# A change to a kernel

A Trainium2 kernel in raw Bass for eight cores. Each change is traced through the code before it is run; then its result is given, and at the end why.

## The inputs

From the reference program:

~~~python
D_MODEL = 2048
BATCH = 4
SEQ = 2048
DEPTH = 1
DEC_BATCH = 128
DEC_SEQ = 4
D_A = D_MODEL // 2
D_B = D_MODEL - D_A
DK = 128
H_A = D_A // DK
DV = D_A // H_A
CONV_W = 3
N_META = 16
CHUNK = 64
D_FF = -(-8 * D_MODEL // (3 * 256)) * 256
ALPHA = (2 * DEPTH) ** 0.25
BETA = (8 * DEPTH) ** -0.25
LN_EPS = 1e-5
RMS_EPS = 1e-6
N_IN = 2 * H_A * DK + 2 * H_A * DV + 3 * D_B
def setup_inputs(seed: int = 0) -> dict:
    key = jax.random.key(seed)
    ks = jax.random.split(key, 24)
    nrm = lambda i, shape: jax.random.normal(ks[i], shape, jnp.float32)
    col_scale = jnp.concatenate([
        jnp.ones((2 * H_A * DK,)),
        jnp.full((H_A * DV,), BETA),
        jnp.ones((H_A * DV + 2 * D_B,)),
        jnp.full((D_B,), BETA),
    ]).astype(jnp.float32)
    return {
        "x_prompt": nrm(0, (BATCH, SEQ, D_MODEL)),
        "x_sample": nrm(1, (DEC_BATCH, DEC_SEQ, D_MODEL)),
        "state_hgrn": 0.5 * nrm(2, (DEPTH, DEC_BATCH, H_A, DK, DV)),
        "state_conv": nrm(3, (DEPTH, DEC_BATCH, CONV_W - 1, D_B)),
        "meta_tokens": nrm(4, (N_META, D_MODEL)),
        "ln0_g": 1.0 + 0.02 * nrm(5, (D_MODEL,)),
        "ln0_b": 0.02 * nrm(6, (D_MODEL,)),
        "w_in": nrm(7, (DEPTH, D_MODEL, N_IN)) * D_MODEL ** -0.5 * col_scale,
        "b_f": 0.1 * nrm(8, (DEPTH, H_A * DK)),
        "lb_param": 0.1 * nrm(9, (DEPTH + 1, H_A * DK)),
        "gnorm_g": 1.0 + 0.02 * nrm(10, (DEPTH, H_A * DV)),
        "conv_w": nrm(11, (DEPTH, CONV_W, D_B)) * CONV_W ** -0.5,
        "w_o": nrm(12, (DEPTH, D_MODEL, D_MODEL)) * D_MODEL ** -0.5 * BETA,
        "ln1_g": 1.0 + 0.02 * nrm(13, (DEPTH, D_MODEL)),
        "ln1_b": 0.02 * nrm(14, (DEPTH, D_MODEL)),
        "w_gate": nrm(15, (DEPTH, D_MODEL, D_FF)) * D_MODEL ** -0.5,
        "w_up": nrm(16, (DEPTH, D_MODEL, D_FF)) * D_MODEL ** -0.5,
        "w_down": nrm(17, (DEPTH, D_FF, D_MODEL)) * D_FF ** -0.5 * BETA,
        "ln2_g": 1.0 + 0.02 * nrm(18, (DEPTH, D_MODEL)),
        "ln2_b": 0.02 * nrm(19, (DEPTH, D_MODEL)),
    }
~~~

## The kernel

This version passes the check below. Parts that the changes do not touch are left out, as marked.

~~~python
import os
import numpy as np
from contextlib import ExitStack
import concourse.bass as bass
import concourse.mybir as mybir
from concourse.bass_utils import run_bass_kernel_spmd
F32 = mybir.dt.float32
BF16 = mybir.dt.bfloat16
AF = mybir.ActivationFunctionType
ALU = mybir.AluOpType
D = 2048
KC = 16
NH = 8
# ... lines 14 to 58 left out
def own_blocks(i):
    if i == 0:
        return [("z", 0), ("q", 0), ("g", 0)]
    if i == NH:
        return [("c", NH - 1), ("x", NH - 1), ("b", NH - 1)]
    return [("z", i), ("c", i - 1), ("x", i - 1), ("g", i), ("q", i), ("b", i - 1)]
OWN_ORDER = [blk for i in range(NH + 1) for blk in own_blocks(i)]
# ... lines 66 to 68 left out
def prev_step(i, kind, gi):
    if i == 0:
        return None
    return (PREV_LAST if i == NH else PREV_STEP).get((kind, gi))
def head_steps(i, kind, gi):
    if i == 0:
        return range(5) if (kind, gi) == ("g", 2) else []
    return [HEAD_STEP[(kind, gi)]] if (kind, gi) in HEAD_STEP and i < NH else []
# ... lines 77 to 124 left out
def weight_units():
# ... lines 126 to 128 left out
    for h in range(NH):
        units.append(("col", 128, "w_in", 1024 + 128 * h))
    for kind, j in OWN_ORDER:
# ... lines 132 to 134 left out
    for kind, g, u in FFN_STEPS:
# ... lines 136 to 149 left out
U_OWN = U_ZP + NH
# ... lines 151 to 182 left out
def build_nc():
    nc = bass.Bass("TRN2", target_bir_lowering=False)
    def din(name, shape):
        return nc.dram_tensor(name, shape, F32, kind="ExternalInput").ap()
    def dout(name, shape):
        return nc.dram_tensor(name, shape, F32, kind="ExternalOutput").ap()
    xo = din("xo", [1024, D]); xs = din("xs", [66, D]); xp = din("xp", [TP, D])
    sh = din("sh", [16, NH, 128, 128]); scin_d = din("sc", [32, 1024])
# ... lines 191 to 197 left out
    s_p = dout("s_p", [NH, 128, 128]); s_s = dout("s_s", [16, NH, 128, 128])
# ... lines 199 to 201 left out
    with es:
# ... lines 203 to 211 left out
        Sf = sb("Sf", [128, NH, 128], F32)
        Sb = sb("Sb", [128, NH, 128], BF16)
# ... lines 214 to 219 left out
        lp = sb("lp", [128, 2, NH], F32)
        Go = sb("Go", [128, NH, 9], F32); Gp = sb("Gp", [128, NH, 9], F32)
        gl = sb("gl", [128, 2, 9], F32); lg8 = sb("lg8", [128, NH], F32)
        C2s = sb("C2s", [128, NH, 16], F32)
# ... lines 224 to 265 left out
        Sin3 = [misc[:, 1024 * i:1024 * (i + 1)].rearrange("p (h v) -> p h v", h=NH) for i in range(4)]
        Sf_flat = Sf[:].rearrange("p h v -> p (h v)")
        hb = [words(16384, 1024).bitcast(BF16), Sf_flat.bitcast(BF16)]
        km3 = Sf_flat[:, 0:512].bitcast(BF16).rearrange("p (h k) -> p h k", h=NH)
        ks_all = mask_pre[:, 0:1024].rearrange("p (h k) -> p h k", h=NH)
# ... lines 271 to 302 left out
        heads = range(NH)
        hg = [(h, g) for h in range(NH) for g in range(3)]
# ... lines 305 to 320 left out
        ps_S = sig("ps_S", [(h, c) for h in range(NH) for c in range(9)])
# ... lines 322 to 334 left out
        a_kv = sig("a_kv", [(h, r) for h in range(NH) for r in range(2)])
        a_S = sig("a_S", [(h, c) for h in range(NH) for c in range(8)])
        a_sc = sig("a_sc", [(h, r) for h in range(NH) for r in range(2)]); a_fin = sig("a_fin", heads)
# ... lines 338 to 360 left out
        for h in range(NH):
# ... lines 362 to 368 left out
        for kind, g, half in FFN_STEPS:
# ... lines 370 to 382 left out
        def tensor_program(e):
# ... lines 384 to 429 left out
            def pre_hook(s):
                kv, tr = pre_pieces(s)
                for h, r in kv:
                    pre_kv(h, r)
                for h, r in tr:
                    pre_T(h, r)
# ... lines 436 to 543 left out
            for h in range(NH):
                w_wait(e, U_ZP + h)
                wv = unit_view(U_ZP + h)
                for gi, (c0, c1) in enumerate(PRE3):
# ... lines 548 to 554 left out
                    pre_hook(s)
            for i in range(NH + 1):
                for nb, (kind, j) in enumerate(own_blocks(i)):
# ... lines 558 to 561 left out
                    for gi, (c0, c1) in enumerate(OWN3):
# ... lines 563 to 571 left out
                        if i == 0:
                            pre_hook(24 + 3 * nb + gi)
# ... lines 574 to 614 left out
            def samp_kv(j):
# ... lines 616 to 620 left out
                for h in range(NH):
# ... lines 622 to 694 left out
        def scalar_program(e):
# ... lines 696 to 756 left out
            def pre_hook(s):
                for h, r in pre_pieces(s)[1]:
                    pre_copy(h, r)
# ... lines 760 to 790 left out
                else:
                    e.wait_ge(a_out.sem, a_out.at[(h - 2, 2)])
                act(g2[h % 2][:, c0:c1], ps[:, gi, 0:c1 - c0], AF.Silu).then_inc(g_si.sem)
            def c_copy(j, gi):
                c0, c1 = OWN3[gi]
                e.wait_ge(c_fm.sem, c_fm.at[(j, gi)])
                if j > 0:
                    e.wait_ge(x_u.sem, x_u.at[(j - 1, 2)])
                act(ct[:, c0:c1], ps[:, gi, 0:c1 - c0], AF.Copy).then_inc(c_ev.sem)
            def u_last(j):
                e.wait_ge(x_t0.sem, x_t0.at[j])
                act(ulast[:, j, :], U[:, 1024:1026], AF.Copy)
                act(ulast_s[:, j, :].rearrange("p (s t) -> p s t", t=2), Us[:, :, 4:6], AF.Copy).then_inc(x_ul.sem)
            def keys_copy(h, r):
                e.wait_ge(a_T.sem, a_T.at[(h, r)])
                if r < 2:
                    if h > 0:
                        e.wait_ge(a_kv.sem, a_kv.at[(h - 1, r)])
                    else:
                        e.wait_ge(ps_kv.sem, ps_kv.at[(7, 2)])
                    ins = act(katok[r].rearrange("p c k -> p (c k)"), psb[:, 3, 0:512], AF.Copy)
                else:
                    ins = act(ks_all[:64, h, :], psb[:64, 3, 0:128], AF.Copy)
                ins.then_inc(a_gk.sem)
            def head_step(h, n):
                if n < 2:
                    keys_copy(h, n)
                elif n == 3:
                    keys_copy(h, 2)
            def square(h, r):
                ncol = 512 if r < 2 else 64
                bank = 6 + r if r < 2 else 5
                e.wait_ge(a_o.sem, a_o.at[(h, r)])
                if r == 2:
                    e.wait_ge(a_r.sem, a_r.at[(h, 0)])
                elif h > 0:
                    e.wait_ge(a_r.sem, a_r.at[(h - 1, 2)])
                act(gsq[r % 2][:, 0:ncol], ps[:, bank, 0:ncol], AF.Square).then_inc(a_sq.sem)
            def rms(h, r):
                ncol = 512 if r < 2 else 64
                e.wait_ge(a_r.sem, a_r.at[(h, r)])
                if r > 0:
                    e.wait_ge(a_on.sem, a_on.at[(h, r - 1)])
                elif h > 0:
                    e.wait_ge(a_on.sem, a_on.at[(h - 1, 2)])
                act(grs[:, 0:ncol], ps[:, 4, 0:ncol], AF.Ln, scale=1.0 / 128.0, bias=RMS_EPS).then_inc(a_lg.sem)
                e.wait_ge(a_lg.sem, a_lg.at[(h, r)])
                act(grs[:, 0:ncol], grs[:, 0:ncol], AF.Exp, scale=-0.5).then_inc(a_rs.sem)
            def prev_head(h, n):
                if n == 2:
                    square(h, 0)
                elif n == 3:
                    square(h, 1)
                elif n == 4:
                    rms(h, 0)
                elif n == 5:
                    square(h, 2)
                elif n >= 6:
                    rms(h, n - 5)
            e.dma_start(out=cst[:], in_=consts_d).then_inc(ld_cst, 16)
            r0 = 0
            for src, n in ((b_f.rearrange("(h p) -> h p", p=128), 8), (gnorm_g.rearrange("(h p) -> h p", p=128), 8),
                           (conv_w.rearrange("i (j p) -> (i j) p", p=128), 24), (lb_param.rearrange("r (h p) -> (r h) p", p=128), 16)):
                e.dma_start(out=vecs[r0:r0 + n, :], in_=src).then_inc(ld_vec, 16)
                r0 += n
            e.dma_start(out=scin, in_=scin_d).then_inc(ld_sc, 16)
            e.wait_ge(lb_d, 1)
            act(oml, oml, AF.Sigmoid).then_inc(lb_a)
            e.wait_ge(sct_t, 1)
            act(scT.rearrange("p j s -> p (j s)"), ps[:, 0, 0:256], AF.Copy).then_inc(sct_a)
            ln0_norm(0)
            ln0_norm(1)
            for t in range(NLN + 4):
                if t + 2 < NLN:
                    ln0_norm(t + 2)
                if t < NLN:
                    ln0_evac(t)
                for n in v_step(t - 1):
                    v_evac(n)
            e.wait_ge(cols_d, 1)
# ... lines 871 to 885 stand in the diff
                        elif kind == "c":
                            c_copy(j, gi)
                        elif kind == "g" and not (i == 0 and gi == 0):
                            if i == 0 and gi == 1:
                                g_silu(0, 0)
                            g_silu(j, gi)
                        elif kind == "q":
                            q_silu(j, gi)
                        if kind == "z" and gi == 2:
                            z_log(j)
                        n = prev_step(i, kind, gi)
                        if n is not None:
                            prev_head(i - 1, n)
                        if (i > 0 and (kind, gi) == ("c", 0) and i < NH) or (i == 0 and (kind, gi) == ("z", 2)):
                            z_exp(i)
                        if kind == "x" and gi == 2:
                            u_last(j)
                        for n in head_steps(i, kind, gi):
                            head_step(i, n)
            for t, (c0, R) in enumerate(OWN_TILES):
                e.wait_ge(ld_r[t], 16)
                act(resid[t][:R], resid[t][:R], AF.Identity, scale=mvs[:R, t, 0:1], bias=mvs[:R, t, 1:2]).then_inc(r_n.sem)
            def ln1_evac(t):
                c0, R = OWN_TILES[t]
                b0 = 4 + 2 * (t % 2)
                e.wait_ge(n_T.sem, n_T.at[t])
                for i in range(2):
                    ins = act(hT[:, 8 * i:8 * i + 8, c0:c0 + R],
                              psb[:, b0 + i, :].rearrange("p (k t) -> p k t", t=128)[:, :, 0:R], AF.Copy)
                ins.then_inc(n_ea.sem)
            for t in range(9):
                q, R = t % 4, OWN_TILES[t][1]
                rstd(sm_[q], mv_[q], R, n_mv, n_lg, n_rs, t)
                e.wait_ge(n_rs.sem, n_rs.at[t])
                act(sm_[q][:R, 1:2], sm_[q][:R, 3:4], AF.Copy, scale=sm_[q][:R, 0:1]).then_inc(n_nb.sem)
                e.wait_ge(n_nb.sem, n_nb.at[t])
                act(resid[t][:R], resid[t][:R], AF.Identity, scale=sm_[q][:R, 0:1], bias=sm_[q][:R, 1:2]).then_inc(n_xn.sem)
                if t >= 4:
                    ln1_evac(t - 4)
            def silu_gate(m):
                c0, c1 = H_GROUPS[gu_block(m % 6)[0]]
                n = c1 - c0
                e.wait_ge(f_gu.sem, f_gu.at[m])
                if m >= 2:
                    e.wait_ge(f_ac.sem, f_ac.at[m - 2])
                act(sgt[m % 2][:, 0:n], ps[:, 0 if m % 2 == 0 else 2, 0:n], AF.Silu).then_inc(f_sg.sem)
            for m in range(12 * NFG):
                silu_gate(m)
                if m < 2:
                    ln1_evac(5 + 2 * m)
                    ln1_evac(6 + 2 * m)
                if m == 7:
                    e.wait_ge(f_t1, 1)
                    act(cout2, ps[:2, 6:8, :].rearrange("p b c -> p (b c)"), AF.Copy).then_inc(f_c1)
                elif m == 9:
                    e.wait_ge(f_t2, 1)
                    e.wait_ge(st_c, 16)
                    act(cout, ps[:32, 6:8, :].rearrange("p b c -> p (b c)"), AF.Copy).then_inc(f_c2)
            for t in range(9):
                q, R = t % 4, OWN_TILES[t][1]
                rstd(sm_[q], mv_[q], R, y_mv, y_lg, y_rs, t)
                e.wait_ge(y_rs.sem, y_rs.at[t])
                act(sm_[q][:R, 1:2], sm_[q][:R, 3:4], AF.Copy, scale=sm_[q][:R, 0:1]).then_inc(y_nb.sem)
                e.wait_ge(y_nb.sem, y_nb.at[t])
                for a0, a1 in LN2_PARTS[t]:
                    act(resid[t][:R, a0:a1], resid[t][:R, a0:a1], AF.Identity,
                        scale=sm_[q][:R, 0:1], bias=sm_[q][:R, 1:2]).then_inc(y_xn.sem)
        def vector_program(e):
            def tensor(out, in0, in1, op):
                return e.tensor_tensor(out=out, in0=in0, in1=in1, op=op)
            def scalar(out, in0, s1, op0, s2=None, op1=None):
                if op1 is None:
                    return e.tensor_scalar(out=out, in0=in0, scalar1=s1, scalar2=None, op0=op0)
                return e.tensor_scalar(out=out, in0=in0, scalar1=s1, scalar2=s2, op0=op0, op1=op1)
            def fused(out, in0, s, in1, op0, op1):
                return e.scalar_tensor_tensor(out=out, in0=in0, scalar=s, in1=in1, op0=op0, op1=op1)
            def ln0_stats(t):
                q, R = t % 4, LN_ROWS[t]
                e.wait_ge(ld_x[t % 3], 16 * (t // 3 + 1))
                for i in range(4):
# ... lines 966 to 995 left out
            def pre_keys(h):
                e.wait_ge(pz_e.sem, pz_e.at[h])
                if h >= 2:
                    e.wait_ge(ps_t.sem, ps_t.at[(h - 2, 2)])
                fused(kap[h % 2][:, 0:16], sgp[h % 2][:, 0:16], oml[:, h:h + 1], bp[h % 2][:, 0:16], ALU.mult, ALU.mult)
                fused(kap[h % 2][:, 16:TP], sgp[h % 2][:, 16:TP], omlf[:, h:h + 1], bp[h % 2][:, 16:TP],
                      ALU.mult, ALU.mult).then_inc(pz_ka.sem)
# ... lines 1003 to 1014 left out
            def pre_hook(s):
                for h, r in pre_pieces(s)[0]:
                    pre_state(h, r)
# ... lines 1018 to 1080 left out
            def head_out(h, r):
                ncol = 512 if r < 2 else 64
                bank = 6 + r if r < 2 else 5
                t0 = OC + 512 * r if r < 2 else SC
                e.wait_ge(a_rs.sem, a_rs.at[(h, r)])
                if (h, r) != (0, 0):
                    e.wait_ge(a_out.sem, a_out.at[(h, r - 1) if r > 0 else (h - 1, 2)])
                tensor(gon[:, 0:ncol], ps[:, bank, 0:ncol], grs[:, 0:ncol], ALU.mult).then_inc(a_on.sem)
                e.wait_ge(a_on.sem, a_on.at[(h, r)])
                e.wait_ge(g_si.sem, g_si.at[(h, 2)])
                fused(aT[:, h, t0:t0 + ncol], gon[:, 0:ncol], gn[:, h:h + 1], g2[h % 2][:, t0:t0 + ncol],
                      ALU.mult, ALU.mult).then_inc(a_out.sem)
            def prev_head(h, n):
                if n < 2:
                    mask(h, n)
                elif n == 3:
                    mask(h, 2)
                elif n == 4:
                    head_out(h, 0)
                elif n >= 6:
                    head_out(h, n - 5)
            def conv_in(j, gi):
                c0, c1 = OWN3[gi]
                c1p = min(c1, SC)
                e.wait_ge(x_fm.sem, x_fm.at[(j, gi)])
                if gi == 0:
                    e.wait_ge(c_ev.sem, c_ev.at[(j, 2)])
                    if j > 0:
                        e.wait_ge(x_ul.sem, x_ul.at[j - 1])
                ins = tensor(U[:, c0:c1p], ps[:, gi, 0:c1p - c0], ct[:, c0:c1p], ALU.mult)
                if gi == 2:
                    ins = tensor(Us[:, :, 2:6], ps[:, 2, SC - c0:TO - c0].rearrange("p (s t) -> p s t", t=4),
                                 ct[:, SC:TO].rearrange("p (s t) -> p s t", t=4), ALU.mult)
                ins.then_inc(x_u.sem)
            def conv_taps(j):
                cvs = cv[:, 1024:1088].rearrange("p (s t) -> p s t", t=4)
                e.tensor_copy(out=Us[:, :, 0:2], in_=scT[:, j, :].rearrange("p (s t) -> p s t", t=2)).then_inc(x_t0.sem)
                e.wait_ge(x_t0.sem, x_t0.at[j])
                e.wait_ge(x_u.sem, x_u.at[(j, 2)])
                if j > 0:
                    e.wait_ge(b_y.sem, b_y.at[(j - 1, 2)])
                scalar(cv[:, 0:1024], U[:, 2:1026], cw[:, j, 2:3], ALU.mult).then_inc(x_t1.sem)
                e.wait_ge(x_t1.sem, x_t1.at[j])
                fused(cv[:, 0:1024], U[:, 1:1025], cw[:, j, 1:2], cv[:, 0:1024], ALU.mult, ALU.add).then_inc(x_t2.sem)
                scalar(cvs, Us[:, :, 2:6], cw[:, j, 2:3], ALU.mult).then_inc(x_s0.sem)
                e.wait_ge(x_t2.sem, x_t2.at[j])
                fused(cv[:, 0:1024], U[:, 0:1024], cw[:, j, 0:1], cv[:, 0:1024], ALU.mult, ALU.add)
                e.wait_ge(x_s0.sem, x_s0.at[j])
                fused(cvs, Us[:, :, 1:5], cw[:, j, 1:2], cvs, ALU.mult, ALU.add).then_inc(x_s1.sem)
                e.wait_ge(x_s1.sem, x_s1.at[j])
                fused(cvs, Us[:, :, 0:4], cw[:, j, 0:1], cvs, ALU.mult, ALU.add).then_inc(x_cv.sem)
            def conv_out(j, gi):
                c0, c1 = OWN3[gi]
                a, b = max(c0, OC), min(c1, SC)
                e.wait_ge(b_fm.sem, b_fm.at[(j, gi)])
                e.wait_ge(x_cv.sem, x_cv.at[j])
                ins = tensor(aT[:, 8 + j, a:b], ps[:, gi, a - c0:b - c0], cv[:, a - 2:b - 2], ALU.mult)
                if gi == 2:
                    ins = tensor(aT[:, 8 + j, SC:SC + 64], ps[:, 2, SC - c0:TO - c0], cv[:, 1024:1088], ALU.mult)
                ins.then_inc(b_y.sem)
            e.wait_ge(vec_t, 1)
            e.tensor_copy(out=bfr, in_=ps[:, 1, 0:8])
            e.tensor_copy(out=gn, in_=ps[:, 1, 8:16])
            for i in range(3):
                e.tensor_copy(out=cw[:, :, i], in_=ps[:, 1, 16 + 8 * i:24 + 8 * i])
            e.tensor_copy(out=lp[:].rearrange("p r h -> p (r h)"), in_=ps[:, 1, 40:56]).then_inc(vec_c)
            e.wait_ge(ld_cst, 16)
            e.tensor_copy(out=identb[:], in_=ident)
            e.wait_ge(vec_c, 1)
            scalar(bfneg, bfr, -1.0, ALU.mult)
            tensor(oml, lp[:, 1, :], lp[:, 0, :], ALU.subtract).then_inc(lb_d)
            e.wait_ge(lb_a, 1)
            scalar(omlf, oml, flag, ALU.mult).then_inc(omlf_d)
            scalar(noml, oml, -1.0, ALU.mult)
            e.wait_ge(omlf_d, 1)
            scalar(nomlf, omlf, -1.0, ALU.mult).then_inc(cols_d)
            ln0_stats(0)
            for t in range(1, NLN):
                ln0_stats(t)
                ln0_gain(t - 1)
# ... lines 1161 to 1180 stand in the diff
                                conv_taps(j)
                        elif kind == "b":
                            conv_out(j, gi)
                        if i > 0 and kind == "c" and gi == 1 and i < NH:
                            z_keys(i)
# ... lines 1186 to 1192 stand in the diff
                        if kind == "q" and gi == 2:
                            q_scale(i)
                        for n in head_steps(i, kind, gi):
                            head_step(i, n)
            def wo_add(m):
                n, t = m // 9, m % 9
                R = OWN_TILES[t][1]
                rs = resid[t][:R, 512 * n:512 * (n + 1)]
                e.wait_ge(wo_fm.sem, wo_fm.at[m])
                if n == 0:
                    e.wait_ge(r_b.sem, r_b.at[t])
                tensor(rs, rs, ps[:R, wo_bank(m), :], ALU.add).then_inc(wo_ad.sem)
            def wo_stats(m):
                n, t = m // 9, m % 9
                R = OWN_TILES[t][1]
                e.wait_ge(wo_ad.sem, wo_ad.at[m])
                return e.bn_stats(out=stn[:R, t, n, :], in_=resid[t][:R, 512 * n:512 * (n + 1)])
            def ln1_gain(t):
                R = OWN_TILES[t][1]
                e.wait_ge(n_xn.sem, n_xn.at[t])
                tensor(resid[t][:R], resid[t][:R], lnA[:R], ALU.mult).then_inc(n_g.sem)
            e.wait_ge(ld_B, 32)
            scalar(lnB, lnB, ALPHA, ALU.mult).then_inc(ln_sc)
            e.wait_ge(ld_A, 32)
            for t, (c0, R) in enumerate(OWN_TILES):
                rt = resid[t]
                e.wait_ge(r_n.sem, r_n.at[t])
                tensor(rt[:R], rt[:R], lnA[:R], ALU.mult).then_inc(r_g.sem)
                if t >= 3:
                    wo_add(t - 3)
            for m in range(6, 27):
                wo_add(m)
                wo_stats(m - 6)
            for m in range(21, 27):
                wo_stats(m)
            e.wait_ge(ld_A, 48)
            for t, (c0, R) in enumerate(OWN_TILES):
# ... lines 1230 to 1241 stand in the diff
                if j > 0:
                    e.wait_ge(u_kv.sem, u_kv.at[j - 1])
                scalar(km3[:64], ks_all[:64, :, :], sel[:64, j:j + 1], ALU.mult).then_inc(u_km.sem)
                e.wait_ge(ld_s3[sl], 16 * (j // 4 + 1))
                tensor(Sin3[sl], Sin3[sl], C2s[:, :, j:j + 1].broadcast_to([128, NH, 128]), ALU.mult).then_inc(u_de.sem)
            def samp_add(j):
                sl = j % 4
                e.wait_ge(u_kv.sem, u_kv.at[j])
                e.wait_ge(u_de.sem, u_de.at[j])
                tensor(Sin3[sl], Sin3[sl], ps[:, 6:8, :].rearrange("p b (h v) -> p (b h) v", v=128), ALU.add).then_inc(u_S.sem)
            def gate_up(g, u):
                for x in range(6):
                    gi, bb = gu_block(x)
                    c0, c1 = H_GROUPS[gi]
                    m = 12 * g + 6 * u + x
                    e.wait_ge(f_sg.sem, f_sg.at[m])
                    if x == 0 and u == 0 and g >= 2:
                        e.wait_ge(f_dn.sem, f_dn.at[dn_first(g - 2) + 35])
                    tensor(actT[g % 2][:, 2 * u + bb, c0:c1], sgt[m % 2][:, 0:c1 - c0], ps[:, 2 * (m % 2) + 1, 0:c1 - c0],
                           ALU.mult).then_inc(f_ac.sem)
                    if m + 1 in SAMP_STEPS:
                        if m + 1 == SAMP_STEPS[0]:
                            e.wait_ge(n_T.sem, n_T.at[8])
                        samp_scale(SAMP_STEPS.index(m + 1))
                    if m in SAMP_STEPS:
                        samp_add(SAMP_STEPS.index(m))
            def add_down(m, n, t):
                R = OWN_TILES[t][1]
                rs = resid[t][:R, 512 * n:512 * (n + 1)]
                e.wait_ge(f_dn.sem, f_dn.at[m])
                if m < 36:
                    e.wait_ge(n_bf.sem, n_bf.at[t])
                    fused(rs, rs, ALPHA, ps[:R, dn_bank(m), :], ALU.mult, ALU.add).then_inc(f_ad.sem)
                else:
                    tensor(rs, rs, ps[:R, dn_bank(m), :], ALU.add).then_inc(f_ad.sem)
            def ln2_stats(m, n, t):
                R = OWN_TILES[t][1]
                e.wait_ge(f_ad.sem, f_ad.at[m])
                return e.bn_stats(out=stt_[t % 4][:R, n, :], in_=resid[t][:R, n * 512:(n + 1) * 512])
            def ln2_gain(t):
                R = OWN_TILES[t][1]
                for i, (a0, a1) in enumerate(LN2_PARTS[t]):
                    e.wait_ge(y_xn.sem, y_xn.at[t + i])
                    tensor(resid[t][:R, a0:a1], resid[t][:R, a0:a1], lnA[:R, a0:a1], ALU.mult).then_inc(y_g.sem)
            def down(g):
                if g > 0:
                    e.wait_ge(f_ad.sem, f_ad.at[dn_first(g) - 1])
                for x in range(36):
                    n, t = dn_tile(x, False)
                    add_down(dn_first(g) + x, n, t)
            def down_last():
                first = dn_first(NFG - 1)
                e.wait_ge(f_ad.sem, f_ad.at[first - 1])
                e.wait_ge(ld_A, 64)
                for t in range(9):
                    q, R, m = t % 4, OWN_TILES[t][1], first + 4 * t
                    add_down(m, 0, t)
                    for n in range(1, 4):
# ... lines 1300 to 1311 stand in the diff
                    e.wait_ge(y_g.sem, y_g.at[8 + i])
                    tensor(resid[8][:64, a0:a1], resid[8][:64, a0:a1], lnB[:64, a0:a1], ALU.add).then_inc(y_bl.sem)
            for kind, g, u in FFN_STEPS:
                if kind == "gu":
                    gate_up(g, u)
                elif g < NFG - 1:
                    down(g)
                else:
                    down_last()
        def gpsimd_program(e):
            def load_units(a, b):
                for u in range(a, b):
                    kind, width, name, o = UNITS[u]
                    for last in UNIT_USES[u][1]:
                        done, key = unit_done[last]
                        e.wait_ge(done.sem, done.at[key])
                    if kind == "pair":
                        for i, name in enumerate(("w_gate", "w_up")):
                            e.dma_start(out=unit_view(u)[:, i], in_=mats[name][:, o:o + width].rearrange("(k p) c -> p k c", p=128)
                                        ).then_inc(w_ld[unit_slot(u)], 16)
                        continue
                    src = mats[name][:, o:o + width] if kind == "col" else mats[name][o:o + 256, :]
                    e.dma_start(out=unit_view(u), in_=src.rearrange("(k p) c -> p k c", p=128)).then_inc(w_ld[unit_slot(u)], 16)
            def ln1_bias(t):
                R = OWN_TILES[t][1]
                e.wait_ge(n_g.sem, n_g.at[t])
                if t == 1:
                    e.wait_ge(st_sp, 16)
                if t >= 2:
                    e.wait_ge(n_T.sem, n_T.at[t - 2])
                e.tensor_tensor(out=hb[t % 2][:R], in0=resid[t][:R], in1=lnB[:R], op=ALU.add).then_inc(n_b.sem)
            def ln1_resid(t):
                R = OWN_TILES[t][1]
                e.tensor_tensor(out=resid[t][:R], in0=resid[t][:R], in1=lnB[:R], op=ALU.add).then_inc(n_bf.sem)
            def ln0_bias(t):
                R = LN_ROWS[t]
                e.wait_ge(ln_g.sem, ln_g.at[t])
                if t == 0:
                    e.wait_ge(ld_B, 16)
                if t >= 2:
                    e.wait_ge(ln_T.sem, ln_T.at[t - 2])
                e.tensor_tensor(out=hb0[t % 2][:R], in0=xst[t % 3][:R], in1=lnB[:R], op=ALU.add).then_inc(ln_b.sem)
            def load_states(h):
                if h >= 2:
                    e.wait_ge(a_o.sem, a_o.at[(h - 2, 2)])
                e.dma_start(out=S0b[h % 2], in_=sh[:, h].rearrange("j k v -> k j v")).then_inc(ld_si[h % 2], 16)
            load_units(0, U_ZP + 1)
            e.memset(mask_own[:], 1.0).then_inc(masks)
            e.memset(mask_pre[:], 1.0).then_inc(masks)
            e.wait_ge(masks, 2)
            e.memset(mask_own[:, OC:OC + 1024].rearrange("p (c t) -> p c t", t=128)[:, :, 0:1], 0.0)
            e.memset(mask_own[:, SC:SC + 64].rearrange("p (c t) -> p c t", t=4)[:, :, 0:1], 0.0)
            e.memset(mask_own[:, 0:1], 0.0).then_inc(masks)
            e.memset(mask_pre[:, 16:TP].rearrange("p (c t) -> p c t", t=128)[:, :, 0:1], 0.0)
            e.memset(mask_pre[:, 0:1], 0.0).then_inc(masks)
            for t in range(NLN):
                ln0_bias(t)
            load_units(U_ZP + 1, U_OWN + 3)
            load_states(0)
            for n, (kind, j) in enumerate(OWN_ORDER):
                if n >= 3:
                    load_units(U_OWN + n, U_OWN + n + 1)
                    if kind == "c" and j + 1 < NH:
                        load_states(j + 1)
            load_units(U_WO, U_WO + 3)
            e.wait_ge(b_fm.sem, b_fm.at[(7, 2)])
            load_units(U_WO + 3, U_WO + 6)
            e.wait_ge(ln_sc, 1)
            for t, (c0, R) in enumerate(OWN_TILES):
                e.wait_ge(r_g.sem, r_g.at[t])
                e.tensor_tensor(out=resid[t][:R], in0=resid[t][:R], in1=lnB[:R], op=ALU.add).then_inc(r_b.sem)
            load_units(U_WO + 6, U_GROWN)
            e.wait_ge(ld_B, 48)
            for t in range(5):
                ln1_bias(t)
            e.wait_ge(wo_fm.sem, wo_fm.at[35])
            load_units(U_GROWN, U_GROWN + 2)
            for t in range(5, 9):
                ln1_bias(t)
            load_units(U_GROWN + 2, U_GROWN + 4)
# ... lines 1392 to 1489 left out
def kernel(x_prompt, x_sample, state_hgrn, state_conv, meta_tokens, ln0_g, ln0_b,
# ... lines 1491 to 1528 left out
    hp = np.zeros((1, 4, NH, 128, 128), np.float32)
    cp = np.zeros((1, 4, 2, 1024), np.float32)
    hs = np.zeros((1, 128, NH, 128, 128), np.float32)
# ... lines 1532 to 1542 left out
~~~

## The check

Each version is built for the chip and then run in the instruction-level simulator with its race detector on. The run must end, and the outputs must be finite and agree with the reference within bounds. A version can fail by a data race, a semaphore race, a deadlock, NaN or inf, wrong values, a read of memory that it has not written, or a refusal by the build. The simulator fills memory that was never written with NaN and refuses most reads of bytes that still belong to an earlier tile.

## Change 1, to the kernel above

~~~diff
--- before.py
+++ after.py
@@ -871,15 +871,18 @@
             for P in range(4):
                 for x in range(6):
                     pre_sigmoid(2 * P + x // 3, x % 3)
-                    pre_hook(6 * P + x)
+                    if x >= 2:
+                        pre_hook(6 * P + x)
                 pre_log(2 * P)
                 pre_log(2 * P + 1)
+                pre_hook(6 * P + 6)
                 pre_exp(2 * P)
+                pre_hook(6 * P + 7)
                 pre_exp(2 * P + 1)
             for i in range(NH + 1):
                 for nb, (kind, j) in enumerate(own_blocks(i)):
                     for gi in range(3):
-                        if i == 0:
+                        if i == 0 and 3 * nb + gi > 1:
                             pre_hook(24 + 3 * nb + gi)
                         if kind == "z":
                             z_sigmoid(j, gi)
@@ -1161,20 +1164,19 @@
             ln0_gain(NLN - 1)
             e.wait_ge(masks, 4)
             for P in range(4):
-                for x in range(6):
+                for x in range(2, 6):
                     pre_hook(6 * P + x)
-                    if P > 0 and x == 1:
-                        pre_keys(2 * P - 1)
                 pre_gate(2 * P)
+                pre_hook(6 * P + 6)
                 pre_gate(2 * P + 1)
                 pre_keys(2 * P)
+                pre_hook(6 * P + 7)
+                pre_keys(2 * P + 1)
             for i in range(NH + 1):
                 for nb, (kind, j) in enumerate(own_blocks(i)):
                     for gi in range(3):
-                        if i == 0:
+                        if i == 0 and 3 * nb + gi > 1:
                             pre_hook(24 + 3 * nb + gi)
-                            if (kind, gi) == ("z", 1):
-                                pre_keys(7)
                         if kind == "x":
                             conv_in(j, gi)
                             if gi == 2:
@@ -1186,7 +1188,7 @@
                         n = prev_step(i, kind, gi)
                         if n is not None:
                             prev_head(i - 1, n)
-                        if kind == "z" and gi == 2:
+                        if (i, kind, gi) == (0, "z", 2) or (0 < i < NH and (kind, gi) == ("c", 0)):
                             z_gate(i)
                         if i == 0 and (kind, gi) == ("q", 0):
                             z_keys(0)
@@ -1230,12 +1232,13 @@
                 q = t % 4
                 wo_add(27 + t)
                 wo_stats(27 + t).then_inc(n_bn.sem)
-                if t > 0:
-                    ln1_gain(t - 1)
                 e.wait_ge(n_bn.sem, n_bn.at[t])
                 e.bn_aggr(out=mv_[q][:R, :], in_=stn[:R, t].rearrange("p a b -> p (a b)")).then_inc(n_ag.sem)
                 e.wait_ge(n_ag.sem, n_ag.at[t])
                 scalar(sm_[q][:R, 3:4], mv_[q][:R, 0:1], -1.0, ALU.mult).then_inc(n_mv.sem)
+                if t > 1:
+                    ln1_gain(t - 2)
+            ln1_gain(7)
             ln1_gain(8)
             def samp_scale(j):
                 sl = j % 4
@@ -1300,12 +1303,12 @@
                         add_down(m + n, n, t)
                         ln2_stats(m + n - 1, n - 1, t)
                     ln2_stats(m + 3, 3, t).then_inc(y_bn.sem)
-                    if t > 0:
-                        ln2_gain(t - 1)
                     e.wait_ge(y_bn.sem, y_bn.at[t])
                     e.bn_aggr(out=mv_[q][:R, :], in_=stt_[q][:R].rearrange("p a b -> p (a b)")).then_inc(y_ag.sem)
                     e.wait_ge(y_ag.sem, y_ag.at[t])
                     scalar(sm_[q][:R, 3:4], mv_[q][:R, 0:1], -1.0, ALU.mult).then_inc(y_mv.sem)
+                    if t > 0:
+                        ln2_gain(t - 1)
                 ln2_gain(8)
                 e.wait_ge(ld_B, 64)
                 for i, (a0, a1) in enumerate(LN2_PARTS[8]):
~~~

### Trace

1. The diff by hunk.
 - Hunk 1 (scalar, lines 871-): `pre_hook(6P+0)` and `pre_hook(6P+1)` leave the sigmoid loop. `pre_hook(6P+6)` goes before `pre_exp(2P)` and `pre_hook(6P+7)` before `pre_exp(2P+1)`. In the own loop, hooks 24 and 25 are dropped. Touches psb bank 3 copies and the pre-head buffers.
 - Hunk 2 (vector, 1161-): the same shift, with `pre_keys(2P+1)` after `pre_hook(6P+7)`, and the `x == 1` and `("z", 1)` calls removed. Touches `kap`, `sgp`, `bp`, `gl`, the pre states.
 - Hunk 3 (vector, 1186-): `z_gate(i)` for 0 < i < 8 moves from (z,2) to (c,0).
 - Hunk 4 (vector): `ln1_gain` runs two tiles behind, after `n_mv`; `mv_`, `sm_`, `resid`, n_g.
 - Hunk 5 (vector): `ln2_gain(t-1)` moves after `y_mv`; `mv_`, `sm_`, `resid`, y_g.

2. Coverage of the hooks. Old scalar sequence: s = 0..23, then 24..32 at i = 0. New: P=0 gives 2,3,4,5,6,7; P=1 gives 8..13; P=3 gives 20..25; the own loop gives 26..32. Vector gives the same. Every step from 2 to 32 occurs once, in ascending order. Only 0 and 1 vanish. A piece there would need keys of a head; the earliest, `pre_keys(0)`, followed hook 5 on the old vector queue and follows hook 6 now. The scalar queue ran hooks 0 and 1 before any `pre_exp`, so a piece there would already have blocked it. Steps 0 and 1 are empty.

3. Order of increments. `pre_keys` runs 0,1 | 2,3 | ... | 6,7, as before: old 0 | 1,2 | 3,4 | 5,6 | 7. pz_ka counts by head keep their meaning. `pre_exp` keeps order 0..7.

4. Can scalar deadlock at `pre_hook(6P+6)`? It runs `pre_copy(h, r)` for the transposes of that step, now before `pre_exp(2P)`. `pre_keys(2P)` waits `pz_e.at[2P]`, which `pre_exp(2P)` gives. So the copy of a (2P, r) piece at step 6P+6 would be a cycle: copy, transpose, keys, exp, copy. The body of `pre_pieces` is left out, so the schedule has to be inferred. The old vector code put `pre_keys(2P+1)` after hook 6P+7, and it waits `ps_t.at[(2P-1, 2)]`. There are 24 pieces in the steps up to 32, since `keys_copy(0, 0)` at (g,2) waits `ps_kv.at[(7, 2)]`. At one piece a step, a start at step 8 puts T(7,2) at 31 and its product at 32; T(2P-1,2) is then at 6P+7, exactly the step before which `pre_keys(2P+1)` stood. A start at 6 would put T(2P-1,2) at 6P+5, leaving the late placement without purpose. The printed evidence favours the start at 8, though the lines are not printed.

5. With that start, steps 6P+6 and 6P+7 transpose (2P-1,1) and (2P-1,2), whose keys were made in pair P-1. For P=0, hooks 6 and 7 are empty. For P=1, hook 12 copies (1,1) and hook 13 (1,2); `pre_keys(1)` ended pair 0. For P=3, hooks 24 and 25 copy (5,1) and (5,2). None needs `pre_exp(2P)`. A start at 7 would also work: T(2P,0) would be at 6P+7, after `pre_exp(2P)` on scalar and after `pre_keys(2P)` on vector.

6. Does TensorE reach those steps? Its hook at 6P+6 follows the matmuls of step 6P+6. The bank must be drained by a `pre_sigmoid` issued in the finished x loop. Step 6P+7 needs a `pre_sigmoid` of that loop too, also earlier. At P=3 step 24 is the own z projection, gi 0; step 25 uses bank 1. Scalar's `z_sigmoid(0, 0)` comes later, and its bank is wanted again only at step 27. No cycle.

7. Vector side of pair P. `pre_gate(2P)` and `pre_gate(2P+1)` need the logs, both before the scalar hooks. Hook 6P+6 runs `pre_state`, for products TensorE issues before its transposes in that step; these need copies from step 6P+5 or earlier. Hook 6P+7 needs at most the copy of 6P+6, which scalar does before `pre_exp(2P)`. `pre_exp(2P)` needs the first gate, ahead of hook 6P+6. `pre_exp(2P+1)` needs the second gate, ahead of `pre_keys(2P)`. `pre_keys(2P)` waits `ps_t.at[(2P-2, 2)]`, step 6P+4; `pre_keys(2P+1)` waits `ps_t.at[(2P-1, 2)]`, step 6P+7, whose psb predecessor is copied at hook 6P+6. Both arrive.

8. Overwriting of `sgp` and `bp`. Keys of head 2P+1 stay ahead of the next pair's gates in vector order; reuse by head 2P+3 is likely still later than its last reader. `kap` reuse keeps its printed `ps_t` wait. `pre_gate` bodies are left out; the two gates keep their relative order.

9. Hunk 3: is the gate still ahead of its reader? Scalar runs `z_exp(i)` at (c,0), after its `prev_head`; vector runs `prev_head` at (c,0), then `z_gate(i)`. Could vector's `prev_head` wait for something behind `z_exp`? `head_out(h, r)` waits `a_rs`, given by `rms(h, r)` at the same n. `rms(h, r)` waits `a_on.at[(h, r-1)]`, given at n-1. `c_copy(j, 0)` waits `x_u.at[(j-1, 2)]`, from the previous i. `z_keys(i)` stands at (c,1), after the gate. For i = 0 it stays at (z,2); i = 8 has no z block. Order holds.

10. Hunk 4: coverage. Iterations t=2..8 give gains 0..6, then 7 and 8; n_g stays ordered. Is the reuse of `mv_[q]` and `sm_[q]` guarded? Formerly `n_xn.at[t-1]` preceded `bn_aggr(t)`. Now iteration t-1 waited `n_xn.at[t-3]`. At t=4 this is `n_xn.at[1]`, after scalar's last read for tile 0; at t=8, `n_xn.at[5]`, after tile 4. The Trainium skill's PSUM page calls the ScalarE queue strict FIFO, and scalar's own `n_rs` and `n_nb` waits make `n_xn(t-4)` follow its earlier reads; the count then needs that increment as well. Closed.

11. Can the later gain starve TensorE? Scalar does `ln1_evac(t - 4)` after n_xn(t); evac(0) at t=4 needs gain(0), made at vector t=2. Evac(4) at t=8 needs gain(4), made at t=6. For j ≥ 2, transposing tile j reuses banks 4 + 2·(j%2), so it follows evac(j-2), which follows n_mv(j+2), which follows wo_fm(29+j). Gain(j) now needs that same wo_fm(29+j), so it adds no new cycle there. Tiles 0 and 1 rest on TensorE lines left out.

12. Hunk 5: gains 0..7 occur in t=1..8, then `ln2_gain(8)`. Before `bn_aggr(t)`, iteration t-1 has waited y_xn of t-2; at t=4 that is tile 2, later than tile 0. `stt_` reuse is on vector with a `y_ag` wait between. `y_mv(t)` needs nothing from `ln2_gain(t-1)`, so moving it only lets scalar start sooner. The resid rows of tiles t-1 and t are different buffers.

13. Weighing. No race, stale read or new operand appears. The riskiest new access is scalar's `pre_hook(6P + 6)` ahead of `pre_exp(2P)`, a deadlock only if head 2P's first transpose is at step 6P+6; the old placement of `pre_keys` after hook 6P+7, with its `ps_t` wait, points to 6P+8. The forecast is a pass, with deadlock as the remaining risk.

Verdict before the run: it passes the check (chance of passing: 85 in 100).

### Result

The version passed the check. It also gave the right result on a Trainium2 chip.

## Why change 1 passed

A near version deadlocked:

~~~text
DeadlockException: Deadlock detected!
simulate(): machine quiescent with 5 timeline(s) still parked — deadlock:
  Core 0: PE waits for ACT, ACT waits for PE.
  Core 0: PE is stuck at I-2301 (EventSemaphore, just before kernel.py:427): ps_gk (Sem154) is 19 and must be >= 20. ACT I-13891 (Activation, kernel.py:697) would add 1, but comes 2 instructions after I-13889, where ACT is stuck; 3 more instructions would add to it.
  Core 0: ACT is stuck at I-13889 (EventSemaphore, just before kernel.py:697): ps_t (Sem153) is 20 and must be >= 21. PE I-2309 (Matmult, kernel.py:416) would add 1, but comes 8 instructions after I-2301, where PE is stuck; 3 more instructions would add to it.
[cut]
~~~

From that version to this one:

~~~diff
--- before.py
+++ after.py
@@ -883,5 +883,5 @@
                 for nb, (kind, j) in enumerate(own_blocks(i)):
                     for gi in range(3):
-                        if i == 0 and nb + gi > 1:
+                        if i == 0 and 3 * nb + gi > 1:
                             pre_hook(24 + 3 * nb + gi)
                         if kind == "z":
@@ -1176,5 +1176,5 @@
                 for nb, (kind, j) in enumerate(own_blocks(i)):
                     for gi in range(3):
-                        if i == 0 and nb + gi > 1:
+                        if i == 0 and 3 * nb + gi > 1:
                             pre_hook(24 + 3 * nb + gi)
                         if kind == "x":
~~~

The place easiest to break is the scalar queue's set of steps in the i = 0 blocks. TensorE, unchanged, calls `pre_hook(24 + 3 * nb + gi)` for all nine steps 24 to 32. Scalar now does 24 and 25 earlier, so its guard must drop exactly those two. `3 * nb + gi > 1` does that.

The near version's `nb + gi > 1` also drops (nb, gi) = (1, 0), step 27, on scalar and vector. One transpose then has no copy. The message fits: `ps_t` is 20 but `ps_gk` only 19. PE waits for `ps_gk` 20 before its next transpose; ACT has gone on and waits for `ps_t` 21. With the increments listed, `ps_t` would reach 20 + 1 + 3 = 24 and `ps_gk` 19 + 1 + 3 = 23: one copy missing out of 24. The skipped vector hook is the same error, but the printed lines of the message, which is cut, do not name that queue.

The deciding rule comes from the code, and the message shows it: every step in which TensorE issues a transpose must also be run by the queue whose copy gives the increment that TensorE waits for later. The early `pre_hook(6P + 6)` is safe because transposes run one a step from step 8 (likely; the 20th then falls on step 27), so it copies a head of the previous pair.

The trace in hindsight. The forecast was right. Step 2 decided it, by enumerating hooks 2 to 32 with none missing. Step 9 is false in "given at n-1": `rms(h, 1)` runs at n = 6, while `head_out(h, 0)` gives its `a_on` at n = 4. Step 11 is false in "For j ≥ 2": the chain through n_mv(j+2) holds for j = 2 to 6, since `ln1_evac(5)` and later come in the gate loop. Step 4 is false in "exactly the step before which": the old code ran `pre_keys(2P+1)` after hook 6P+7, as step 4 itself says earlier. None of these changes the verdict. Steps 4, 5 and 7 rested on an inferred start at step 8, because `pre_pieces` is left out; the near run's counts fit that start. Steps 6, 8 and 11 also leaned on left-out lines, and the pass settles in the simulator that no deadlock lies there; the chip run gave the right result.

To carry over. When steps of a hook shared by several queues are moved between loops, list the step numbers each queue executes with the guard evaluated at every loop pair, and check that the queues that wait and those that increment cover the same set, steps without work aside.
